# A change to a kernel

A Trainium2 kernel in raw Bass. Each change is traced through the code before it is run; then its result is given, and at the end why.

## The inputs

From the reference program:

~~~python
D_MODEL = 2048
BATCH = 1
SEQ = 256
DEPTH = 1
CHUNK = 64
Q_BLOCK = 128
ROPE_THETA = 10000.0
EPS = 1e-6
NEG = -1e30
A_HEADS = 8
A_QK_DIM = 64
A_V_DIM = 2 * A_QK_DIM
A_WIDTH = A_HEADS * A_V_DIM
B_HEADS = 16
B_KV_HEADS = 4
B_HEAD_DIM = 64
B_WIDTH = B_HEADS * B_HEAD_DIM
B_KV_WIDTH = B_KV_HEADS * B_HEAD_DIM
WINDOW = 128
WINDOW_CHUNKS = WINDOW // CHUNK
D_FF = 5632
CONV_WIDTH = 3
IN_SIZES = (A_HEADS * 2 * A_QK_DIM, A_HEADS * 2 * A_QK_DIM, A_WIDTH,
            B_WIDTH, B_KV_WIDTH, B_KV_WIDTH, D_MODEL, D_MODEL)
IN_WIDTH = sum(IN_SIZES)
N_MOD = 6
kernel_name = "hybrid_diffattn_swa_convffn_block"
_drawn_inputs = setup_inputs
def setup_inputs(seed: int = 0) -> dict:
    key = jax.random.key(seed)
    ks = jax.random.split(key, 24)
    L, D = DEPTH, D_MODEL
    f32 = jnp.float32
    def nrm(k, shape, s):
        return jax.random.normal(k, shape, f32) * s
    return {
        "x": nrm(ks[0], (BATCH, SEQ, D), 1.0),
        "c": nrm(ks[1], (BATCH, D), 1.0),
        "w_mod": nrm(ks[2], (L, D, N_MOD * D), 0.5 * D ** -0.5),
        "b_mod": nrm(ks[3], (L, N_MOD * D), 0.01),
        "g_pre_mix": 1.0 + nrm(ks[4], (L, D), 0.05),
        "g_post_mix": 1.0 + nrm(ks[5], (L, D), 0.05),
        "w_in": nrm(ks[6], (L, D, IN_WIDTH), D ** -0.5),
        "lambda_q1": nrm(ks[7], (L, A_QK_DIM), 0.1),
        "lambda_k1": nrm(ks[8], (L, A_QK_DIM), 0.1),
        "lambda_q2": nrm(ks[9], (L, A_QK_DIM), 0.1),
        "lambda_k2": nrm(ks[10], (L, A_QK_DIM), 0.1),
        "g_subln": 1.0 + nrm(ks[11], (L, A_V_DIM), 0.05),
        "w_proj_a": nrm(ks[12], (L, A_WIDTH, D), A_WIDTH ** -0.5),
        "w_proj_b": nrm(ks[13], (L, B_WIDTH, D), B_WIDTH ** -0.5),
        "sinks": nrm(ks[14], (L, B_HEADS), 0.5),
        "w_o": nrm(ks[15], (L, D, D), D ** -0.5),
        "g_pre_ffn": 1.0 + nrm(ks[16], (L, D), 0.05),
        "g_post_ffn": 1.0 + nrm(ks[17], (L, D), 0.05),
        "w_up": nrm(ks[18], (L, D, 2 * D_FF), D ** -0.5),
        "conv_w": nrm(ks[19], (L, CONV_WIDTH, 2 * D_FF), CONV_WIDTH ** -0.5),
        "conv_b": nrm(ks[20], (L, 2 * D_FF), 0.01),
        "w_down": nrm(ks[21], (L, D_FF, D), D_FF ** -0.5),
    }
def setup_inputs(seed=0):
    import zlib
    import numpy as np
    out = dict(_drawn_inputs(seed))
    spreads = {}
    factors = {'b_mod': 3.306,
     'g_pre_mix': 3.949,
     'g_post_mix': 3.579,
     'lambda_q1': 46.32,
     'lambda_k1': 64.0,
     'lambda_q2': 32.69,
     'lambda_k2': 50.164,
     'g_subln': 3.69,
     'sinks': 64.0,
     'g_pre_ffn': 2.965,
     'g_post_ffn': 4.076,
     'conv_b': 8.0}
    for name, (base, spread) in spreads.items():
        noise = np.random.default_rng([zlib.crc32(name.encode()), seed]).standard_normal(out[name].shape)
        drawn = base * np.exp(spread * noise) if base else spread * noise
        out[name] = __import__('jax').numpy.asarray(drawn.astype(out[name].dtype))
    for name, factor in factors.items():
        out[name] = (out[name] * factor).astype(out[name].dtype)
    return out
~~~

## The kernel

This version passes the check below. Parts that the changes do not touch are left out, as marked.

~~~python
from contextlib import ExitStack
import numpy as np
import concourse.bass as bass
from concourse import mybir
from concourse.bass import ds
ALU = mybir.AluOpType
ACT = mybir.ActivationFunctionType
AX = mybir.AxisListType
F32 = mybir.dt.float32
F32R = mybir.dt.float32r
BF16 = mybir.dt.bfloat16
P = 128
D = 2048
S = 256
# ... lines 15 to 19 left out
QA, KA, VA, QB, KB, VB, GA, GB = 0, 1024, 2048, 3072, 4096, 4352, 4608, 6656
# ... lines 21 to 33 left out
RAW = 4
HL = 2
NBLK = 4
W_K2048, W_K1024, W_DOWN = 8, 4, KF // 2
MU = 256
MU_A = 512
# ... lines 40 to 47 stand in the diff
E_AT, PT_AT, STAGE_AT = 0, 1536, 2688
Y_AT, YF_AT = 768, 1536
VEC_AT, LAM_AT = 1536, 2304
XN_AT, NORM_AT, SQ_AT = 512, 1536, 2688
CONV_AT, GELU_AT, U_AT, Z_AT, ZSQ_AT = 0, 1024, 1536, 1536, 2560
SCRATCH = 3712
class Tally:
    def __init__(self, sem):
        self.sem, self.k, self.step = sem, 0, None
# ... lines 57 to 67 left out
def build(nc, x, c, w_mod, b_mod, g_pre_mix, g_post_mix, w_in, lq1, lk1, lq2, lk2, g_subln,
          w_proj_a, w_proj_b, sinks, w_o, g_pre_ffn, g_post_ffn, w_up, conv_w, conv_b, w_down,
          identity_in, cos_in, sin_in, mask_q_in, mask_k_in, out):
    with ExitStack() as ctx:
        def sb(name, shape, dt=F32):
            return ctx.enter_context(nc.sbuf_tensor(name, shape, dt))
        def sem(name):
            return ctx.enter_context(nc.semaphore(name))
        raw = sb("raw", [P, RAW, 1024])
        w_hi = sb("w_hi", [P, HL, 2, 512], F32R)
        w_lo = sb("w_lo", [P, HL, 2, 512], F32R)
# ... lines 79 to 92 left out
        acc = sb("acc", [P, 2, MU])
# ... lines 94 to 102 left out
        def at(name, offset, shape, dt=F32):
            return nc.alloc_sbuf_tensor_at(name, shape, dt, offset=base + offset)
        KB1 = 1024
        x_tok = at("x_tok", 0, [P, NT, D])
        rot = at("rot", 0, [P, 26, S])
        sig = at("sig", 0, [P, 2 * KD, S])
        q_raw = at("q_raw", 32 * KB1, [P, 26, S])
        y_ab = at("y_ab", 32 * KB1, [P, 16, 2 * S], F32R)
        y_t = at("y_t", 32 * KB1, [P, KD, S])
        v_tok = at("v_tok", 64 * KB1, [P, NT, 1280])
        mask_f = at("mask_f", 64 * KB1, [2, 128 + 768])
        qk = at("qk", 74 * KB1, [P, 26, S])
        k_dup = at("k_dup", 100 * KB1, [P, B_KV_HEADS, S])
# ... lines 116 to 122 stand in the diff
        psum = ctx.enter_context(nc.psum_tensor("psum", [P, 8, 512], F32))
        def scr(off, *shape):
            n = int(np.prod(shape))
            v = scratch[:, off:off + n]
            if len(shape) == 2:
                v = v.rearrange("p (a b) -> p a b", a=shape[0])
            return v
        cos_t, sin_t = scr(0, S), scr(S, S)
# ... lines 131 to 137 stand in the diff
        block_done = sem("block_done")
        block_free = sem("block_free")
        mac_step = sem("mac_step")
        acc_joined = sem("acc_joined")
        mod_summed = sem("mod_summed")
        mod_kept = sem("mod_kept")
        s_vec, s_x, s_const, s_att_in = sem("s_vec"), sem("s_x"), sem("s_const"), sem("s_att_in")
        s_ones, s_c = sem("s_ones"), sem("s_c")
        s_vec_tr, s_vec_kept, s_silu, s_sig = sem("s_vec_tr"), sem("s_vec_kept"), sem("s_silu"), sem("s_sig")
        s_xtr, s_xt = sem("s_xtr"), sem("s_xt")
        sq_ready, sq_used = sem("sq_ready"), sem("sq_used")
        s_mean, s_root, s_rstd = sem("s_mean"), sem("s_root"), sem("s_rstd")
        norm_f, norm_hi, h_ready = sem("norm_f"), sem("norm_hi"), sem("h_ready")
        v_chain = sem("v_chain")
        s_lam_in, s_lam = sem("s_lam_in"), sem("s_lam")
        qk_cos, rot_done, rope_done, dup_done, staged = (sem("qk_cos"), sem("rot_done"), sem("rope_done"),
                                                         sem("dup_done"), sem("staged"))
        s_scores, s_nmax, s_exp, s_es_in, s_es = sem("s_scores"), sem("s_nmax"), sem("s_exp"), sem("s_es_in"), sem("s_es")
        s_comb, s_ptr, s_pt, s_pv = sem("s_comb"), sem("s_ptr"), sem("s_pt"), sem("s_pv")
        s_ssq, s_split, s_sqrt, s_y, s_ytr, y_ready = (sem("s_ssq"), sem("s_split"), sem("s_sqrt"), sem("s_y"),
                                                       sem("s_ytr"), sem("y_ready"))
        sq_joined = sem("sq_joined")
        summed = sem("summed")
        s_gate, merged = sem("s_gate"), sem("merged")
        conv_step, s_gelu, act_step, act_ready = sem("conv_step"), sem("s_gelu"), sem("act_step"), sem("act_ready")
        z_ready, z_tr, z_kept = sem("z_ready"), sem("z_tr"), sem("z_kept")
# ... lines 164 to 170 stand in the diff
                  ("down", 2, 44, 2, "W" * 44, 0)]
# ... lines 172 to 180 stand in the diff
            pos[name] = dict(w=w, g=g, r=r, m=m, its=its, ws=ws, gs=gs, pat=pat, us=us, used=w - g)
            w, g, r, m = w + its * ws, g + its * gs, r + its * len(pat), m + its * us
        UNITS = m
        assert (UNITS + MU_SHIFT) * MU == N_MOD * D
        def spots(pat):
            return [p for p, kind in enumerate(pat) if kind == "W"] + [len(pat), len(pat) + 1]
        def per_token(v):
# ... lines 188 to 193 stand in the diff
        mod_v = w_mod[0].rearrange("(q k p) n -> q p k n", p=P, k=4)
        mod_a = w_mod[0].rearrange("(q k p) n -> q p k n", p=P, k=2)
        in_v = w_in[0].rearrange("(q k p) n -> q p k n", p=P, k=2)
        pa_v = w_proj_a[0].rearrange("(q k p) n -> q p k n", p=P, k=2)
        pb_v = w_proj_b[0].rearrange("(q k p) n -> q p k n", p=P, k=2)
        wo_v = w_o[0].rearrange("(q k p) n -> q p k n", p=P, k=2)
        up_v = w_up[0].rearrange("(q k p) n -> q p k n", p=P, k=2)
# ... lines 201 to 206 stand in the diff
        def raw_m(j):
            return raw[:, j].rearrange("p (k n) -> p k n", k=4)
        @block.sync
        def _(sp):
            def slot_free(st, i, p, before=None):
                q, n = pos[st], i
                if p < RAW and before:
                    q = pos[before]
                    n = q["its"]
                back = len(q["pat"]) if p < RAW else 0
                seen = q["pat"][:p - RAW + 1 + back]
                us, ws = (q["us"], q["ws"]) if back else (0, 0)
                if seen[-1] == "M":
                    sp.wait_ge(mac_step, 16 * (q["m"] - us) + 16 * q["us"] * n + 4 * seen.count("M"))
                else:
                    sp.wait_ge(lo_ready, CREDIT + q["w"] - ws + q["ws"] * n + seen.count("W"))
            def load_m(m, quarter, j):
                sp.dma_start(raw_m(j), mod_v[quarter][:, :, ds(MU * (m + MU_SHIFT), MU)]).then_inc(landed[j], 32)
            def stage(st, i, sources, before=None):
                q = pos[st]
                for p, kind in enumerate(q["pat"]):
                    slot_free(st, i, p, before)
                    k = q["pat"][:p].count(kind)
                    if kind == "M":
                        load_m(q["m"] + q["us"] * i + k // 4, k % 4, p % RAW)
                        continue
                    parts = sources(i, k)
                    for n, part in enumerate(parts):
                        dst = raw_w(p % RAW) if len(parts) == 1 else raw_w(p % RAW)[:, :, 256 * n:256 * n + 256]
                        sp.dma_start(dst, part).then_inc(landed[p % RAW], 32 // len(parts))
# ... lines 237 to 243 stand in the diff
                load_a(0, k, k % RAW_A)
            def load_next(i, first):
                for p, kind in enumerate(WITH_NEXT):
# ... lines 247 to 272 stand in the diff
                stage("gate", i, cols(in_v, GA))
            with loop(sp, 4) as i:
                stage("proj", i, lambda i, n: [(pa_v if n < 4 else pb_v)[n % 4][:, :, ds(512 * i, 512)]])
            with loop(sp, 4) as i:
                stage("wo", i, cols(wo_v, 0))
            def up(first):
                return lambda i, n: [up_v[n][:, :, ds(256 * (i + first), 256)],
                                     up_v[n][:, :, ds(D_FF + 256 * (i + first), 256)]]
            stage("up0", 0, up(0))
# ... lines 282 to 286 left out
            with loop(sp, 2) as i:
                stage("down", i, lambda i, n: [dn_v[n % W_DOWN][:, :, ds(1024 * i + 512 * (n // W_DOWN), 512)]])
            for t in range(NT):
                for half in range(2):
                    sp.wait_ge(s_fin, 2 * t + half + 1)
                    sp.dma_start(out[0].rearrange("(t p) d -> t p d", p=P)[t][:, 1024 * half:1024 * half + 1024],
                                 z_tok[:, t, 1024 * half:1024 * half + 1024]).then_inc(s_out, 16)
            sp.wait_ge(s_out, 32 * NT)
        @block.gpsimd
# ... lines 296 to 302 stand in the diff
                pool.tensor_tensor(xn[:, 2 * j:2 * j + 2, :], xt[:, 2 * j:2 * j + 2, :], per_token(rstd), ALU.mult).then_inc(s_xn, 1)
            def rest_h(i):
                for k in range(2):
                    pool.wait_ge(norm_hi, 2 * i + k + 1)
# ... lines 307 to 333 stand in the diff
            for src in (0, 64):
                for dst in (0, 64):
                    pool.dma_start(k_dup[dst:dst + 64].rearrange("p (a b) s -> p a b s", b=2)[:, :, src // 64, :],
                                   qk[src:src + 64, 24:26, :]).then_inc(dup_done, 16)
            pool.wait_ge(rope_done, 13)
            pool.wait_ge(dup_done, 64)
            with loop(pool, 4) as i:
                for half in range(2):
                    h = 2 * i + half
                    pool.wait_ge(s_scores, ONE + 2 * h)
# ... lines 344 to 348 left out
            with loop(pool, 4) as i:
                a, b, m = scr(0, 4, S), scr(1024, 4, S), scr(2048, 4, S)
                hi = h_hl[:, ds(4 * i, 4), 0:S]
                for grp, v in enumerate((a, b)):
                    pool.wait_ge(s_gate, 2 * i + grp + 1)
                    pool.wait_ge(block_free, NBLK + 4 * (pos["proj"]["g"] + grp) + 8 * i + 4)
                    pool.tensor_tensor(v, v, sig[:, ds(16 * grp + 4 * i, 4), :], ALU.mult).then_inc(merged, 1)
# ... lines 356 to 367 left out
            with loop(pool, 3) as i:
                pool.wait_ge(block_free, NBLK + 4 * pos["wo"]["g"] + 4 * i + 4)
                join_squares(SQ_AT, 2 * i + 1)
            pool.wait_ge(s_rstd, 2)
            for n, j in enumerate(range(X_DVE, KD // 2)):
                yv, xv = y_t[:, 2 * j:2 * j + 2, :], xt[:, 2 * j:2 * j + 2, :]
                pool.tensor_tensor(yv, yv, per_token(rstd), ALU.mult).then_inc(x_pool, 1)
# ... lines 375 to 380 left out
            with loop(pool, KF // 2) as i:
# ... lines 382 to 385 left out
                pool.tensor_tensor(f, f, v, ALU.mult).then_inc(act_step, 1)
# ... lines 387 to 394 left out
        def _(act):
# ... lines 396 to 411 left out
            for k, v in enumerate((lq1, lk1, lq2, lk2)):
                act.dma_start(lam_rows[:, k, :], v.partition_broadcast(P) if v.shape[0] != 1 else v.broadcast_to([P, 64])).then_inc(s_att_in, 16)
            act.dma_start(sink[:, :], sinks.broadcast_to([P, B_HEADS])).then_inc(s_att_in, 16)
# ... lines 415 to 418 left out
            for q in range(8):
                act.wait_ge(s_xtr, q + 1)
                act.activation(xt[:, 2 * q:2 * q + 2, :].rearrange("p a s -> p (a s)"), psum[:, q % 4, :],
                               ACT.Copy).then_inc(s_xt, 1)
# ... lines 423 to 442 left out
            def keep_mod(m, at=None, blocks=2):
                act.wait_ge(mod_summed, m + 3)
                for b in range(blocks):
                    col = ds((2 * (m + MU_SHIFT) if at is None else at) + b, 1)
                    last = act.activation(mod_t[:, col], psum[:, 4, b:b + 1], ACT.Identity, bias=bmod_t[:, col])
                last.then_inc(mod_kept, 1)
# ... lines 449 to 451 left out
            def h_a(i, between):
                act.wait_ge(mod_kept, ONE + 2 * i + 2)
# ... lines 454 to 461 left out
                           2 * i + k, k)
                    if k == 0:
                        between()
            def blk(st, i, grp, b):
# ... lines 466 to 483 stand in the diff
                act.wait_ge(landed[0], 32 * (pos["in3"]["r"] // RAW + 1))
# ... lines 485 to 497 stand in the diff
            keep_a(0, 1)
            act.wait_ge(s_lam_in, 1)
            h_a(0, lambda: round_next(0, 0))
            act.activation(lam[:, 2:4], lam[:, 0:2], ACT.Exp).then_inc(s_lam, 1)
            with loop(act, CHUNKS - 1, 1) as i:
                with_next(i, lambda: round_next(i, 0))
            with_next(CHUNKS - 1, round_in3)
            def round_w(st, i, t):
# ... lines 506 to 508 left out
                act.wait_ge(landed[p % RAW], 32 * (q["r"] // RAW + p // RAW + 1) + 32 * (len(q["pat"]) // RAW) * i)
                grp, s = divmod(t, per)
                if s == 1:
                    act.wait_ge(block_done, ONE + 4 * (q["g"] + grp) + 4 * q["gs"] * i)
                else:
                    act.wait_ge(slot_used, q["used"] + (q["ws"] - q["gs"]) * i + grp * (per - 1) + max(s - 1, 0))
                act.activation(w_hi[:, t % HL], raw_w(p % RAW), ACT.Copy).then_inc(hi_ready, 1)
            def group(st, i, evacuate, grp=0, last=False, first=2, mid=None):
                q = pos[st]
                per = q["ws"] // q["gs"]
                for t in range(grp * per + first, grp * per + per):
                    round_w(st, i, t)
                    if mid and t == grp * per + 2:
                        mid()
                if not last:
                    round_w(st, i, grp * per + per)
                for b in range(NBLK):
                    evacuate(b)
                if not last:
# ... lines 528 to 546 stand in the diff
                act.activation(dst, psum[:, b, 0:256], ACT.Copy).then_inc(block_free, 1)
            group("kv", 0, take_kv)
            with loop(act, 2) as i:
                def take_va(b):
                    if b < NT:
                        blk("va", i, 0, b)
                        act.activation(v_tok[:, b, ds(512 * i, 512)], psum[:, b, :], ACT.Copy).then_inc(block_free, 1 if b == 0 else 3)
                group("va", i, take_va)
            act.wait_ge(rope_done, 13)
            with loop(act, 8) as i:
                round_w("gate", i, 2)
                for pair in range(2):
                    act.wait_ge(s_nmax, 2 * i + pair + 1)
                    for qt in range(NT):
                        lo, n = (0, 128) if qt == 0 else (128, 256)
                        for j in range(2):
                            col = 4 * pair + 2 * qt + j
# ... lines 564 to 574 left out
                for k in range(3):
                    act.wait_ge(s_ptr, 3 * i + k + 1)
                    act.activation(scr(PT_AT, 3, 384)[:, k], psum[:, 4 + k, 0:384], ACT.Copy).then_inc(s_pt, 1)
# ... lines 578 to 590 left out
                for b in range(NBLK):
                    blk("gate", i, 0, b)
                    act.activation(sig[:, ds(4 * i + b, 1), :].rearrange("p a s -> p (a s)"), psum[:, b, 0:S],
                                   ACT.Copy).then_inc(block_free, 1)
                round_w("gate", i, 9)
                keep_mod(pos["gate"]["m"] + i)
            act.wait_ge(block_free, NBLK + 4 * pos["proj"]["g"])
            with loop(act, 4) as i:
                for grp in range(2):
                    def take_proj(b):
# ... lines 601 to 603 left out
                        act.activation(scr(1024 * grp, 4, S)[:, b], psum[:, b, 0:S], ACT.Copy).then_inc(block_free, 1)
# ... lines 605 to 646 left out
            def up(st, i, first, t0=2):
                n = pos[st]["g"] - pos["up0"]["g"]
                def take_u(b):
                    if b == 0:
                        act.wait_ge(act_ready, ONE + n + i)
# ... lines 652 to 654 left out
                    act.activation(scr(CONV_AT, 4, S)[:, b], psum[:, b, 0:S], ACT.Identity,
                                   scale=conv_t[:, 2, ds(ch, 1)], bias=conv_t[:, 3, ds(ch, 1)]).then_inc(block_free, 1)
# ... lines 657 to 664 left out
            def take_z(i, grp, b):
                n = 2 * i + grp
                blk("down", i, grp, b)
                if b == 0:
                    act.wait_ge(z_tr, ONE + n)
                act.activation(scr(Z_AT, 4, S)[:, b], psum[:, b, 0:S], ACT.Copy, scale=gain[:, 3, ds(4 * n + b, 1)])
                act.activation(scr(ZSQ_AT, 4, S)[:, b], psum[:, b, 0:S], ACT.Square).then_inc(block_free, 1)
# ... lines 672 to 679 left out
        def _(dve):
# ... lines 681 to 693 left out
            def mac(m, kt, w_rows, a, spare):
                scalar = silu_c[:, kt:kt + 1]
                if kt == 0:
                    dve.wait_ge(mod_summed, m + spare)
                if kt < 2:
                    dve.tensor_scalar(a[:, kt], w_rows, scalar, None, ALU.mult).then_inc(mac_step, 1)
                else:
                    dve.wait_ge(mac_step, 16 * m + kt - 1)
                    dve.scalar_tensor_tensor(a[:, kt % 2], w_rows, scalar, a[:, kt % 2],
                                             ALU.mult, ALU.add).then_inc(mac_step, 1)
            def mean(n):
                dve.tensor_scalar(rstd[:, :], psum[:, 5, 0:S], 1.0 / D, EPS, ALU.mult, ALU.add).then_inc(s_mean, 1)
                dve.wait_ge(s_root, n + 1)
# ... lines 707 to 713 stand in the diff
                eighth(0, k, k % RAW_A, 32 * (k // RAW_A + 1))
            dve.wait_ge(s_vec_tr, 2)
            mean(0)
            dve.wait_ge(s_vec_tr, 3)
# ... lines 718 to 721 left out
            dve.tensor_scalar(g_sub[:, :], vec_t[:, 80:81], 1.0 - LAMBDA_INIT, None, ALU.mult)
            for k in range(STATS_AT, 16):
                eighth(0, k, k % RAW_A, 32 * (k // RAW_A + 1))
            dve.wait_ge(s_att_in, 16 * 5)
            link(dve.tensor_tensor(lam_rows[:, 0:4:2, :], lam_rows[:, 0:4:2, :], lam_rows[:, 1:4:2, :], ALU.mult))
            dve.tensor_reduce(lam[:, 0:2], lam_rows[:, 0:4:2, :], AX.X, ALU.add).then_inc(s_lam_in, 1)
            dve.tensor_scalar(neg_sink[:, :], sink[:, :], -1.0, None, ALU.mult)
            dve.wait_ge(s_const, 64)
# ... lines 730 to 746 stand in the diff
                dve.tensor_tensor(w_lo[:, t % HL], raw_w(spots(q["pat"])[t] % RAW), w_hi[:, t % HL].bitcast(F32),
                                  ALU.subtract).then_inc(lo_ready, 1)
            def unit(st, i, k):
# ... lines 750 to 756 stand in the diff
                    dve.wait_ge(mac_step, 16 * (q["m"] + i + k // 4) + 16)
                    dve.tensor_tensor(a[:, 0], a[:, 0], a[:, 1], ALU.add).then_inc(acc_joined, 1)
            def weights(st, i, first, last, after=None):
                us = pos[st]["us"]
                for t in range(first, last + 1):
                    if us and t % 2 == 0:
                        unit(st, i, 4 * (us - 1) + t // 2 - 1)
                    rest_w(st, i, t)
                    if after:
                        after(t)
            for t in range(HL):
                dve.wait_ge(hi_ready, pos["in3"]["w"] + t + 1)
                dve.tensor_tensor(w_lo[:, t], raw_w(t), w_hi[:, t].bitcast(F32), ALU.subtract).then_inc(lo_ready, 1)
# ... lines 770 to 788 stand in the diff
                if t not in times:
                    return
# ... lines 791 to 804 stand in the diff
                weights("gate", i, 2, 2)
                for pair in range(2):
                    dve.wait_ge(s_scores, ONE + 2 * i + pair + 1)
                    for qt in range(NT):
# ... lines 809 to 813 left out
                    if pair == 0:
                        dve.tensor_scalar(small[:, NB:NB + 4], small[:, NMAX:NMAX + 4], SCALE, None, ALU.mult).then_inc(s_nmax, 1)
# ... lines 816 to 852 left out
                dve.tensor_scalar(small[:, SPL + 2:SPL + 4], small[:, SS + 2:SS + 4], 1.0 / A_V_DIM, 2.0 ** -40,
                                  ALU.mult, ALU.max).then_inc(s_split, 1)
# ... lines 855 to 863 left out
                for qt in range(NT):
                    o = 256 * qt
                    dve.tensor_scalar(y[:, qt, 0:128], psum[:, 7, o:o + 128], small[:, RR + qt:RR + qt + 1], None, ALU.mult)
                    for k in range(2):
                        lo = 128 + 64 * k
                        col = REC + 4 + 2 * qt + k
# ... lines 870 to 976 left out
        def _(pe):
# ... lines 978 to 1008 left out
            def mod_sum(m, a=acc):
                pe.wait_ge(acc_joined, m - A_UNITS + 1)
                pe.wait_ge(mod_kept, ONE + m)
                for b in range(MU // P):
                    last = pe.matmul(psum[:, 4, b:b + 1], a[:, 0, 128 * b:128 * b + 128], ones[:, 0:1], start=True, stop=True)
                last.then_inc(mod_summed, 1)
            def mod_sum_a(i, part):
                m = 2 * i + part
                pe.wait_ge(mac_step, 16 * m + 16)
                pe.wait_ge(mod_kept, ONE + m)
                for b in range(MU_A // P):
                    for k in range(2):
                        last = pe.matmul(psum[:, 4, b:b + 1], acc_a[:, part, k, 128 * b:128 * b + 128], ones[:, 0:1],
                                         start=(k == 0), stop=(k == 1))
                last.then_inc(mod_summed, 1)
            mod_sum_a(0, 0)
            mod_sum_a(0, 1)
            def slot_wait(sem_, st, i, s, credit=0):
                q = pos[st]
                pe.wait_ge(sem_, credit + q["w"] + q["ws"] * i + s + 1)
            def features(st, i, rhs, banks=range(NBLK), slots=W_K2048, grp=0, need=None, after=None, chunk_rows=2):
                q = pos[st]
                g4 = 4 * (q["g"] + grp) + 4 * q["gs"] * i
                for s in range(slots):
                    t = grp * slots + s
                    h = t % HL
                    slot_wait(hi_ready, st, i, t)
                    if need:
                        need(s)
                    def mm(b, k, part):
                        kt = 2 * s + k
                        wv = w_lo if part == 2 else w_hi
                        x_at = S if part == 1 else 0
                        return pe.matmul(psum[:, b, 0:S], wv[:, h, k, 128 * b:128 * b + 128],
                                         rhs(kt)[:, x_at:x_at + S], start=(s == 0 and k == 0 and part == 0),
                                         stop=(s == slots - 1 and k == 1 and part == 2))
                    if s < slots - 1:
                        for b in banks:
                            if s == 0:
                                pe.wait_ge(block_free, g4 + b + 1)
                            for k in range(2):
                                for part in (0, 1):
                                    mm(b, k, part)
                        slot_wait(lo_ready, st, i, t, CREDIT)
                        for b in banks:
                            for k in range(2):
                                last = mm(b, k, 2)
                        last.then_inc(slot_used, 1)
                    else:
                        slot_wait(lo_ready, st, i, t, CREDIT)
                        for b in banks:
                            for k in range(2):
                                for part in (0, 1, 2):
                                    last = mm(b, k, part)
                            last.then_inc(block_done, 1)
                    if after:
                        after(s)
            def h_rows(kt):
                return h_hl[:, kt, :]
            def mod_after(st, i, at=7):
# ... lines 1069 to 1085 stand in the diff
                for s in range(W_K2048):
                    h = s % HL
                    def mm_tokens(t, k, part):
                        kt, x_at = 2 * s + k, (S if part == 1 else 0) + 128 * t
                        wv = w_lo if part == 2 else w_hi
# ... lines 1091 to 1098 left out
                    slot_wait(hi_ready, st, i, s)
                    if s == 0:
                        pe.wait_ge(block_free, g4 + NBLK)
# ... lines 1102 to 1105 left out
                    slot_wait(lo_ready, st, i, s, CREDIT)
                    for n_job, (mm, b) in enumerate(jobs):
                        for k in range(2):
                            last = mm(b, k, 2)
                        if s == 7:
                            last.then_inc(block_done, 1 if kb or n_job == 0 else 3)
                    if s < 7:
                        last.then_inc(slot_used, 1)
# ... lines 1114 to 1130 left out
            def gate_after(i):
                def after(s):
                    if s == 0:
                        pe.wait_ge(staged, i + 1)
                        pe.wait_ge(mod_kept, ONE + pos["gate"]["m"] + i)
                        scores(i, 0)
                        pe.wait_ge(y_ready, ONE + 2 * i)
# ... lines 1138 to 1147 left out
                    elif s == 5:
                        pe.wait_ge(s_pt, 3 * i + 3)
                        for qt in range(NT):
                            for k, (n, col, out_at) in enumerate(((128, i * 128, 0), (64, None, 128), (64, None, 192))):
                                if col is None:
                                    col = 1024 + (i // 2) * 64
# ... lines 1154 to 1185 left out
            for i in range(4):
                def after(s, i=i):
# ... lines 1188 to 1196 left out
            features("up0", 0, h_rows, need=lambda s: pe.wait_ge(h_ready, H_CREDIT + 12 + s + 1),
                     after=lambda s: mod_sum(first_m + 1, acc_a[:, 1, :, 0:MU]) if s == 1 else
# ... lines 1199 to 1228 left out
            def down_after(g):
                def after(s):
# ... lines 1231 to 1245 left out
def constants():
# ... lines 1247 to 1256 left out
    for half in range(2):
        for qt in range(NT):
            qc = 2 * qt + half
            for k in range(128 if qt == 0 else 256):
                kc = k // CHUNK
                col = k if qt == 0 else 128 + k
# ... lines 1263 to 1281 left out
~~~

## The check

Each version is built for the chip and then run in the instruction-level simulator with its race detector on. The run must end, and the outputs must be finite and agree with the reference within bounds. A version can fail by a data race, a semaphore race, a deadlock, NaN or inf, wrong values, a read of memory that it has not written, or a refusal by the build. The simulator fills memory that was never written with NaN and refuses most reads of bytes that still belong to an earlier tile.

## Change 1, to the kernel above

~~~diff
--- before.py
+++ after.py
@@ -40,8 +40,10 @@
 WITH_MOD = "WWMWWMWWMWWM"
 WITH_THREE = "WWMMMMMMMMMWWMWWMWWM"
 PLAIN = "WWWWWWWW"
-WITH_NEXT = "MMW" * 8
-CHUNKS, RAW_A = 4, 8
+PARTS = 6
+WITH_NEXT = "MWMWMWM" * 4
+WITH_LAST = "WWMMWMWMWMWMWMWMWMWMWMWM"
+CHUNKS, RAW_A = 4, 7
 CREDIT = RAW
 H_CREDIT = 2
 ONE = 1
@@ -116,7 +118,7 @@
         acc_a = at("acc_a", 74 * KB1, [P, 2, 2, MU_A])
         xn = at("xn", 82 * KB1, [P, KD, S])
         part_sum = at("part_sum", 16 * KB1, [P, 2, 4, S])
-        raw_more = [at(f"raw_more{k}", o * KB1, [P, 1024]) for k, o in enumerate((24, 28, 58, 98))]
+        raw_more = [at(f"raw_more{k}", o * KB1, [P, 1024]) for k, o in enumerate((24, 28, 58))]
         act_hl = at("act_hl", 0, [P, KF, 2 * S], F32R)
         x2_tok = nc.alloc_sbuf_tensor_at("x2_tok", [P, NT, D], F32, offset=h_at)
         z_tok = nc.alloc_sbuf_tensor_at("z_tok", [P, NT, D], F32, offset=h_at + 16 * KB1)
@@ -131,7 +133,8 @@
         vec_rows = scr(VEC_AT, 6, P)
         lam_rows = scr(LAM_AT, 4, 64)
         NMAX, NB, SUM, ES, REC, CL, SS, SPL, SQR, RR, WT = 0, 8, 16, 24, 28, 36, 40, 44, 48, 52, 56
-        landed = [sem(f"landed{j}") for j in range(RAW_A)]
+        landed = [sem(f"landed{j}") for j in range(RAW)]
+        landed_a = [sem(f"landed_a{j}") for j in range(RAW_A)]
         hi_ready = sem("hi_ready")
         lo_ready = sem("lo_ready")
         slot_used = sem("slot_used")
@@ -164,7 +167,7 @@
         s_x2tr, s_x2 = sem("s_x2tr"), sem("s_x2")
         s_fin, s_out = sem("s_fin"), sem("s_out")
         s_clamp, s_gain, s_xn, x_dve, x_pool = sem("s_clamp"), sem("s_gain"), sem("s_xn"), sem("x_dve"), sem("x_pool")
-        STAGES = [("in3", 1, 8, 4, WITH_MOD, 1), ("qb", 2, 8, 1, WITH_MOD, 1), ("kv", 1, 8, 1, WITH_MOD, 1),
+        STAGES = [("in3", 1, 2 * PARTS, PARTS, WITH_LAST, 3), ("kv", 1, 8, 1, WITH_MOD, 1),
                   ("va", 2, 8, 1, WITH_MOD, 1), ("gate", 8, 8, 1, WITH_MOD, 1), ("proj", 4, 8, 2, WITH_MOD, 1),
                   ("wo", 4, 8, 1, WITH_MOD, 1), ("up0", 1, 8, 1, WITH_THREE, 3), ("upm", 7, 8, 1, WITH_MOD, 1),
                   ("up", 14, 8, 1, PLAIN, 0),
@@ -172,9 +175,8 @@
         A_UNITS = 2 * D // MU_A
         MU_SHIFT = 2 * D // MU - A_UNITS
         pos = {}
-        pos["in"] = dict(w=0, g=0, its=CHUNKS - 1, ws=8, gs=4, pat=WITH_NEXT, us=0, used=0)
-        w, g = 8 * (CHUNKS - 1), 4 * (CHUNKS - 1)
-        r = (16 + (CHUNKS - 1) * len(WITH_NEXT)) // RAW_A * RAW
+        pos["in"] = dict(w=0, g=0, its=CHUNKS - 1, ws=2 * PARTS, gs=PARTS, pat=WITH_NEXT, us=0, used=0)
+        w, g, r = 2 * PARTS * (CHUNKS - 1), PARTS * (CHUNKS - 1), 0
         m = A_UNITS
         for name, its, ws, gs, pat, us in STAGES:
             assert r % RAW == 0 and len(pat) % RAW == 0
@@ -188,6 +190,8 @@
             return v[:, :].rearrange("p (a s) -> p a s", a=1).broadcast_to([P, 2, S])
         def norm_f32(k):
             return scr(NORM_AT, 2, 512)[:, k].rearrange("p (a s) -> p a s", a=2)
+        def next_spot(n):
+            return [p for p, kind in enumerate(WITH_NEXT) if kind == "W"][n]
         block = ctx.enter_context(nc.Block())
         def loop(e, end, first=0):
             return e.Fori(first, end)
@@ -201,6 +205,7 @@
         dn_v = w_down[0].rearrange("(q k p) n -> q p k n", p=P, k=2)
         def raw_w(j):
             return raw[:, j].rearrange("p (k n) -> p k n", k=2)
+        PART_COLS = [QA, QA + 512, KA, KA + 512, QB, QB + 512]
         def raw_a(j):
             v = raw[:, j] if j < RAW else raw_more[j - RAW][:, :]
             return v.rearrange("p (k n) -> p k n", k=2)
@@ -237,7 +242,7 @@
             def cols(view, first):
                 return lambda i, n: [view[n][:, :, ds(first + 512 * i, 512)]]
             def load_a(i, k, j):
-                sp.dma_start(raw_a(j), mod_a[k % 8][:, :, ds(D * (k // 8) + MU_A * i, MU_A)]).then_inc(landed[j], 32)
+                sp.dma_start(raw_a(j), mod_a[k % 8][:, :, ds(D * (k // 8) + MU_A * i, MU_A)]).then_inc(landed_a[j], 32)
             for k in range(16):
                 if k >= RAW_A:
                     sp.wait_ge(mac_step, 2 * (k - RAW_A + 1))
@@ -247,26 +252,25 @@
                     back = p - RAW_A + (0 if p >= RAW_A else len(WITH_NEXT))
                     mods, ws = WITH_NEXT[:back + 1].count("M"), WITH_NEXT[:back + 1].count("W")
                     if p < RAW_A and first:
-                        sp.wait_ge(mac_step, 2 * (8 + p + 1))
+                        sp.wait_ge(mac_step, 2 * (16 - RAW_A + p + 1))
                     elif WITH_NEXT[back] == "M":
                         sp.wait_ge(mac_step, 32 * i - (32 if p < RAW_A else 0) + 2 * mods)
                     else:
-                        sp.wait_ge(lo_ready, CREDIT + 8 * i - (16 if p < RAW_A else 8) + ws)
-                    n, j = WITH_NEXT[:p].count(kind), p % RAW_A
+                        sp.wait_ge(lo_ready, CREDIT + 2 * PARTS * (i - (2 if p < RAW_A else 1)) + ws)
+                    n, j = WITH_NEXT[:p].count(kind), (16 + p) % RAW_A
                     if kind == "M":
                         load_a(i, n, j)
                     else:
                         src = w_in[0].rearrange("(c k p) n -> c p k n", p=P, k=4)[ds(i - 1, 1)].rearrange("c p k n -> p (c k) n")
-                        sp.dma_start(raw_a(j), src[:, 2 * (n % 2):2 * (n % 2) + 2, 512 * (n // 2):512 * (n // 2) + 512]).then_inc(landed[j], 32)
+                        col = PART_COLS[n // 2]
+                        sp.dma_start(raw_a(j), src[:, 2 * (n % 2):2 * (n % 2) + 2, col:col + 512]).then_inc(landed_a[j], 32)
             load_next(1, True)
             with loop(sp, CHUNKS, 2) as i:
                 load_next(i, False)
             sp.wait_ge(mac_step, 16 * A_UNITS)
             sp.wait_ge(lo_ready, CREDIT + pos["in3"]["w"])
-            stage("in3", 0, lambda i, n: [in_v[6 + n % 2][:, :, 512 * (n // 2):512 * (n // 2) + 512]])
-            with loop(sp, 2) as i:
-                stage("qb", i, cols(in_v, QB))
-            stage("kv", 0, cols(in_v, KB))
+            stage("in3", 0, lambda i, n: [in_v[6 + n % 2][:, :, PART_COLS[n // 2]:PART_COLS[n // 2] + 512]])
+            stage("kv", 0, cols(in_v, KB), before="in3")
             with loop(sp, 2) as i:
                 stage("va", i, cols(in_v, VA))
             with loop(sp, 8) as i:
@@ -296,7 +300,7 @@
         def _(pool):
             pool.memset(ones[:, :], 1.0).then_inc(s_ones, 1)
             pool.wait_ge(s_xtr, 8)
-            for g in range(4):
+            for g in range(PARTS):
                 pool.memset(q_raw[:, 4 * g:4 * g + 4, :], 0.0).then_inc(summed, 1)
             pool.wait_ge(s_rstd, 1)
             for j in range(KD // 2):
@@ -307,27 +311,24 @@
                     pool.tensor_tensor(h_hl[:, ds(4 * i + 2 * k, 2), S:2 * S], norm_f32(k),
                                        h_hl[:, ds(4 * i + 2 * k, 2), 0:S].bitcast(F32), ALU.subtract).then_inc(h_ready, 1)
             def add_part(chunk, g):
-                pool.wait_ge(block_free, NBLK + 16 * chunk + 4 * g + 4)
-                pool.wait_ge(summed, 4 * chunk + g + 1)
+                pool.wait_ge(block_free, NBLK + 4 * PARTS * chunk + 4 * g + 4)
+                pool.wait_ge(summed, PARTS * chunk + g + 1)
                 v = q_raw[:, 4 * g:4 * g + 4, :]
                 pool.tensor_tensor(v, v, part_sum[:, g % 2], ALU.add).then_inc(summed, 1)
             rest_h(0)
             with loop(pool, CHUNKS, 1) as i:
-                for g in range(4):
+                for g in range(PARTS):
                     add_part(i - 1, g)
                 rest_h(i)
-            for g in range(4):
+            for g in range(PARTS):
                 add_part(CHUNKS - 1, g)
             def swap(first, n, group):
                 for a, b in ((0, 32), (32, 0), (64, 96), (96, 64)):
                     pool.dma_start(rot[a:a + 32, ds(first, n), :], q_raw[b:b + 32, ds(first, n), :]).then_inc(rot_done, 16)
                 pool.wait_ge(rot_done, 64 * group + 64)
-            pool.wait_ge(summed, 4 + 4 * CHUNKS)
-            with loop(pool, 4) as i:
+            pool.wait_ge(summed, PARTS * (1 + CHUNKS))
+            with loop(pool, PARTS) as i:
                 swap(4 * i, 4, i)
-            with loop(pool, 2) as i:
-                pool.wait_ge(block_free, NBLK + 4 * pos["qb"]["g"] + 4 * i + 4)
-                swap(16 + 4 * i, 4, i + 4)
             pool.wait_ge(block_free, NBLK + 4 * pos["kv"]["g"] + 4)
             swap(24, 2, 6)
             pool.wait_ge(rope_done, KB_PIECE + 1)
@@ -466,18 +467,18 @@
                 q = pos[st]
                 act.wait_ge(block_done, ONE + 4 * (q["g"] + grp) + 4 * q["gs"] * i + b + 1)
             def take_part(st, chunk, i, g):
-                act.wait_ge(summed, 4 * chunk + g + 3)
+                act.wait_ge(summed, PARTS * chunk + g + PARTS - 1)
                 for b in range(NBLK):
                     blk(st, i, g, b)
                     act.activation(part_sum[:, g % 2, b], psum[:, b, 0:S], ACT.Copy).then_inc(block_free, 1)
             def round_next(prev, n):
                 g, s = divmod(n, 2)
                 if s == 0 and g:
-                    act.wait_ge(slot_used, 4 * prev + g)
+                    act.wait_ge(slot_used, PARTS * prev + g)
                 else:
-                    act.wait_ge(block_done, ONE + 16 * prev + 4 * g)
-                p = 3 * n + 2
-                act.wait_ge(landed[p % RAW_A], 32 * (2 + p // RAW_A + 1) + 96 * prev)
+                    act.wait_ge(block_done, ONE + 4 * PARTS * prev + 4 * g)
+                p = 16 + next_spot(n)
+                act.wait_ge(landed_a[p % RAW_A], 32 * (p // RAW_A + 1) + 32 * (len(WITH_NEXT) // RAW_A) * prev)
                 act.activation(w_hi[:, s], raw_a(p % RAW_A), ACT.Copy).then_inc(hi_ready, 1)
             def round_in3():
                 act.wait_ge(block_done, ONE + 4 * pos["in3"]["g"])
@@ -485,13 +486,13 @@
                 act.activation(w_hi[:, 0], raw_w(0), ACT.Copy).then_inc(hi_ready, 1)
             def with_next(i, between):
                 prev = i - 1
-                for n in range(1, 8):
+                for n in range(1, 2 * PARTS):
                     round_next(prev, n)
                     if n % 2 == 0:
                         take_part("in", prev, prev, n // 2 - 1)
-                    if n == 5:
+                    if n == 9:
                         keep_a(i, 0)
-                take_part("in", prev, prev, 3)
+                take_part("in", prev, prev, PARTS - 1)
                 keep_a(i, 1)
                 h_a(i, between)
             keep_a(0, 0)
@@ -528,19 +529,6 @@
                     round_w(st, i, grp * per + per + 1)
                 if q["us"] and grp == q["gs"] - 1:
                     keep_mod(q["m"] + i + q["us"] - 1)
-            def raw_q(st, i, first):
-                def evacuate(b):
-                    blk(st, i, 0, b)
-                    act.activation(q_raw[:, ds(4 * i + first + b, 1), :].rearrange("p a s -> p (a s)"), psum[:, b, 0:S],
-                                   ACT.Copy).then_inc(block_free, 1)
-                group(st, i, evacuate)
-            act.wait_ge(landed[1], 32 * (pos["in3"]["r"] // RAW + 1))
-            act.activation(w_hi[:, 1], raw_w(1), ACT.Copy).then_inc(hi_ready, 1)
-            for g in range(4):
-                act_take = lambda b: take_part("in3", CHUNKS - 1, 0, g) if b == 0 else None
-                group("in3", 0, act_take, g)
-            with loop(act, 2) as i:
-                raw_q("qb", i, 16)
             def take_kv(b):
                 blk("kv", 0, 0, b)
                 dst = v_tok[:, b, 1024:1280] if b < 2 else q_raw[:, 24 + b - 2, :]
@@ -707,7 +695,7 @@
                 dve.reciprocal(rstd[:, :], rstd[:, :]).then_inc(s_rstd, 1)
                 dve.wait_ge(s_rstd, n + 1)
             def eighth(i, k, j, landed_at):
-                dve.wait_ge(landed[j], landed_at)
+                dve.wait_ge(landed_a[j], landed_at)
                 for n in range(2):
                     mac(2 * i + k // 8, 2 * (k % 8) + n, raw_a(j)[:, n], acc_a[:, k // 8], 1)
             for k in range(STATS_AT):
@@ -730,17 +718,17 @@
             dve.tensor_copy(mask_q[:, :], mask_f[:, 0:128])
             dve.tensor_copy(mask_k[:, :, :].rearrange("p a b -> p (a b)"), mask_f[:, 128:896])
             def rest_next(i, n):
-                dve.wait_ge(hi_ready, 8 * i - 8 + n + 1)
-                dve.tensor_tensor(w_lo[:, n % HL], raw_a((3 * n + 2) % RAW_A), w_hi[:, n % HL].bitcast(F32),
+                dve.wait_ge(hi_ready, 2 * PARTS * (i - 1) + n + 1)
+                dve.tensor_tensor(w_lo[:, n % HL], raw_a((16 + next_spot(n)) % RAW_A), w_hi[:, n % HL].bitcast(F32),
                                   ALU.subtract).then_inc(lo_ready, 1)
             with loop(dve, CHUNKS, 1) as i:
-                for n in range(8):
-                    for k in (2 * n, 2 * n + 1):
-                        p = 3 * n + k % 2
-                        eighth(i, k, p % RAW_A, 32 * (2 + p // RAW_A + 1 - 3) + 96 * i)
-                    if n:
+                for p, kind in enumerate(WITH_NEXT):
+                    n, q = WITH_NEXT[:p].count(kind), 16 + p
+                    if kind == "M":
+                        eighth(i, n, q % RAW_A, 32 * (q // RAW_A + 1) + 32 * (len(WITH_NEXT) // RAW_A) * (i - 1))
+                    elif n:
                         rest_next(i, n - 1)
-                rest_next(i, 7)
+                rest_next(i, 2 * PARTS - 1)
             def rest_w(st, i, t):
                 q = pos[st]
                 dve.wait_ge(hi_ready, q["w"] + q["ws"] * i + t + 1)
@@ -750,7 +738,10 @@
                 q = pos[st]
                 p = [p for p, kind in enumerate(q["pat"]) if kind == "M"][k]
                 dve.wait_ge(landed[p % RAW], 32 * (q["r"] // RAW + p // RAW + 1) + 32 * (len(q["pat"]) // RAW) * i)
-                a, spare = (acc, 2) if q["us"] == 1 else (acc_a[:, k // 4, :, 0:MU], 2 - k // 4) if k < 8 else (acc, 0)
+                if st == "in3":
+                    a, spare = ((acc, 0), (acc_a[:, 0, :, 0:MU], 0), (acc, 1))[k // 4]
+                else:
+                    a, spare = (acc, 2) if q["us"] == 1 else (acc_a[:, k // 4, :, 0:MU], 2 - k // 4) if k < 8 else (acc, 0)
                 for n in range(4):
                     mac(q["m"] + i + k // 4, 4 * (k % 4) + n, raw_m(p % RAW)[:, n], a, spare)
                 if k % 4 == 3:
@@ -770,19 +761,16 @@
             dve.wait_ge(s_lam, 1)
             link(dve.tensor_tensor(lam[:, 4:5], lam[:, 3:4], lam[:, 2:3], ALU.subtract))
             link(dve.tensor_scalar(lam[:, 4:5], lam[:, 4:5], LAMBDA_INIT, None, ALU.subtract))
-            weights("in3", 0, 2, 9)
+            for t in range(2, 2 * PARTS + 2):
+                if t <= 2 * PARTS:
+                    for k in ((0, 1) if t == 2 else (t - 1,)):
+                        unit("in3", 0, k)
+                rest_w("in3", 0, t)
             cos_b = cos_t.rearrange("p (a s) -> p a s", a=1)
             sin_b = sin_t.rearrange("p (a s) -> p a s", a=1)
-            def times_cos(st, i, first):
-                dve.wait_ge(block_free, NBLK + 4 * (pos[st]["g"] + 1) + 4 * i)
-                dve.tensor_tensor(qk[:, ds(4 * i + first, 4), :], q_raw[:, ds(4 * i + first, 4), :],
-                                  cos_b.broadcast_to([P, 4, S]), ALU.mult).then_inc(qk_cos, 1)
-            with loop(dve, 2) as i:
-                weights("qb", i, 2, 9)
-                times_cos("qb", i, 16)
-                dve.wait_ge(summed, 4 + 4 * CHUNKS)
-                dve.tensor_tensor(qk[:, ds(8 * i, 8), :], q_raw[:, ds(8 * i, 8), :], cos_b.broadcast_to([P, 8, S]), ALU.mult).then_inc(qk_cos, 2)
-            dve.wait_ge(qk_cos, 6)
+            def times_cos(first, n):
+                dve.tensor_tensor(qk[:, first:first + n, :], q_raw[:, first:first + n, :],
+                                  cos_b.broadcast_to([P, n, S]), ALU.mult).then_inc(qk_cos, 1)
             pieces = [0, 2, 4, 6, 8, 10, 24, 12, 14, 16, 18, 20, 22]
             assert pieces.index(24) == KB_PIECE
             def rope(times, first, t):
@@ -791,14 +779,23 @@
                 n = first + times.index(t)
                 b = pieces[n]
                 dve.wait_ge(rot_done, 64 * 7 if b == 24 else 64 * (b // 4 + 1))
+                dve.wait_ge(qk_cos, (1, 2, 4, 3)[b // 8])
                 link(dve.tensor_tensor(rot[:, b:b + 2, :], rot[:, b:b + 2, :], sin_b.broadcast_to([P, 2, S]), ALU.mult))
                 dve.tensor_tensor(qk[:, b:b + 2, :], qk[:, b:b + 2, :], rot[:, b:b + 2, :], ALU.add).then_inc(rope_done, 1)
-            weights("kv", 0, 2, 9, lambda t: rope((3, 5, 7, 8, 9), 0, t))
+            def in_kv(t):
+                if t in (2, 3):
+                    dve.wait_ge(summed, PARTS * (1 + CHUNKS))
+                    times_cos(8 * (t - 2), 8)
+                rope((5, 7, 9), 0, t)
+            def in_va(t):
+                if t == 2:
+                    times_cos(16, 8)
+                rope((3, 5, 7, 9), 3, t)
+            weights("kv", 0, 2, 9, in_kv)
             dve.wait_ge(block_free, NBLK + 4 * (pos["kv"]["g"] + 1))
-            dve.tensor_tensor(qk[:, 24:26, :], q_raw[:, 24:26, :], cos_b.broadcast_to([P, 2, S]), ALU.mult).then_inc(qk_cos, 1)
-            dve.wait_ge(qk_cos, 7)
-            weights("va", 0, 2, 9, lambda t: rope((3, 5, 7, 9), 5, t))
-            weights("va", 1, 2, 9, lambda t: rope((3, 4, 5, 6), 9, t))
+            times_cos(24, 2)
+            weights("va", 0, 2, 9, in_va)
+            weights("va", 1, 2, 9, lambda t: rope((2, 3, 4, 5, 6, 7), 7, t))
             LINKS = 13
             with loop(dve, 8) as i:
                 chain.enter(i, LINKS)
@@ -1069,17 +1066,19 @@
                 return lambda s: mod_sum(pos[st]["m"] + i) if s == at else None
             with loop(pe, CHUNKS, 1) as i:
                 prev = i - 1
-                for g in range(4):
+                for g in range(PARTS):
                     features("in", prev, lambda kt: h_hl[:, ds(4 * prev + kt, 1), :].rearrange("p a s -> p (a s)"), slots=2, grp=g,
                              need=lambda s: pe.wait_ge(h_ready, H_CREDIT + 2 * prev + s + 1))
-                    if g % 2:
-                        mod_sum_a(i, g // 2)
-            for g in range(4):
+                    if g in (3, 5):
+                        mod_sum_a(i, g // 2 - 1)
+            for g in range(PARTS):
                 features("in3", 0, lambda kt: h_rows(12 + kt), slots=2, grp=g,
                          need=lambda s: pe.wait_ge(h_ready, H_CREDIT + 6 + s + 1))
-            mod_sum(pos["in3"]["m"])
-            with loop(pe, 2) as i:
-                features("qb", i, h_rows, after=mod_after("qb", i))
+                if g == 1:
+                    mod_sum(pos["in3"]["m"])
+                elif g == 3:
+                    mod_sum(pos["in3"]["m"] + 1, acc_a[:, 0, :, 0:MU])
+            mod_sum(pos["in3"]["m"] + 2)
             def tokens(st, i, col0, n, kb=False):
                 q = pos[st]
                 g4 = 4 * q["g"] + 4 * i
~~~

### Trace

1. The diff, in order.
   - Constants: `PARTS = 6`, a new `WITH_NEXT` of 28, a new `WITH_LAST` of 24, and `RAW_A` 8 to 7.
   - `raw_more` loses the tensor at 98 KiB. `landed` is split into `landed[4]` and `landed_a[7]`.
   - `STAGES`: "in3" takes 12 weights, 6 groups and 3 units; "qb" goes. `pos["in"]` becomes ws=12, gs=6, and r starts at 0.
   - New `next_spot` and `PART_COLS`.
   - sync: `load_a` and `load_next` use `landed_a`; "in3" has new columns; "kv" gets `before="in3"`.
   - gpsimd: 6 memsets, 6 `add_part` per chunk, 6 swaps in one loop.
   - scalar: new counts in `take_part`, `round_next` and `with_next`. A block of 13 lines is removed, with `raw_q`, the rounding of w_hi slot 1, the four "in3" groups and the "qb" loop.
   - vector: `landed_a`, `rest_next`, `unit` for "in3", an explicit "in3" loop, `times_cos` moved from the "qb" loop into "kv" and "va".
   - tensor: 6 groups per chunk, 6 for "in3", three `mod_sum` calls, "qb" gone.

2. Patterns and positions. `WITH_NEXT` is (M W M W M W M)*4: 16 M, 12 W, length 28 = 4*7. `WITH_LAST` has 12 W and 12 M, length 24, so both asserts on RAW hold. "in3": w = 12*3 = 36, g = 18, r = 0, m = 8, used = 18. "kv": w = 48, g = 24, r = 24, m = 11, used = 24. Units before were 1+2 for "in3" and "qb"; now 3, so the UNITS assert is unchanged.

3. Does the 7-slot ring reuse a slot too early? The first 16 eighths take k%7, and next position p takes (16+p)%7. For p=0 the slot is 2, last held by k=9. The wait is `2 * (16 - RAW_A + p + 1)` = 20 mac steps, which is k=9 finished. Later p<7 look at back = p+21 of the previous trip: for i=2, p=1, `WITH_NEXT[22]` is W, with ws = 10, and the wait is CREDIT + 12*0 + 10. That is the tenth residual of trip 1, the reader of that slot. It closes.

4. Landed values. `landed_a[q % 7]` with q=16+p: p=0 gives 32*(16//7+1) = 96, and slot 2 has had k=2, k=9 and this load. Per trip each slot gains 4*32 = 128, matching `32 * (len(WITH_NEXT) // RAW_A)`. Each load waits for its slot's reader, so two loads on one semaphore are not in flight together. "in3" starts on fresh `landed`: `round_in3` waits `landed[0]` at 32. Correct.

5. Memory. q_raw[0:24] spans 32 to 56 KiB; raw_more[2] sits at 58 KiB, beyond all 26 blocks of q_raw. part_sum is 16 to 24 KiB, raw_more[0] begins at 24 KiB. rot[16:24] overlays part_sum, but swaps come after `summed` reaches 6*5 = 30, after the last add. No overlap fault appears.

6. Chunk loop, first trip (prev=0). PE group g, slots 0 and 1: block_done grows by 4 and slot_used by 1 per group. `round_next(0,2)` waits slot_used 1; `round_next(0,3)` waits block_done 1+4. `take_part` for g waits summed 6*chunk+g+5: six memsets plus g-1 adds, so the buffer g%2 was consumed by add g-2. Sound.

7. Could `keep_a(i, 0)` at n=9 block the circle? It needs PE's `mod_sum_a(i, 0)` after g=3, which needs residual n=7 and eight eighths. DVE does the eighth M at p=13 and residual 7 at the W of p=19; hi for n=7 precedes n=9. PE moves, so ACT moves. On trip 3 (prev=2), `round_next` for n=11 brings hi_ready to 36, and lo_ready reaches CREDIT+36, satisfying sync before "in3".

8. sync "in3", p<4, without `before`: p=0 sees pat[20]=W, waiting lo_ready 4+36-12+11 = 39, already past. p=1 sees M, mac_step 16*5+4*11 = 124, below the 128 already awaited. The slots RAW 0..3 load, and `landed[0]` and `landed[1]` arrive.

9. ACT after the chunk loop. `with_next(CHUNKS - 1, round_in3)` calls `round_in3`, which copies `raw_w(0)` into `w_hi[:, 0]` and raises hi_ready to 37. What follows it? `round_w` and `group` are only definitions. Next came the removed lines: the wait on `landed[1]` with `act.activation(w_hi[:, 1], raw_w(1), ...)`, and the `group("in3", 0, act_take, g)` calls. Are they re-added anywhere? The hunk is -528,19 +529,6: three context lines, thirteen deletions, three context lines. The next hunk is -707 +695, offset -12, which is the earlier +1 minus 13, so no addition stands elsewhere between. The lines left out between `def round_w` and its wait are three and lie inside that function, which needs `q`, `per` and `p`. The next ACT action is `group("kv", 0, take_kv)`.

10. PE in "in3", g=0, s=0: `slot_wait(hi_ready, ...)` needs 36+0+1 = 37, met. DVE's `for t in range(HL)`, t=0, waits hi_ready 37 and makes the residual; t=1 waits 38. PE finishes s=0: slot_used reaches 18+1 = 19. At s=1 it waits hi_ready 38.

11. Can ACT's "kv" code supply 38? `group("kv")` starts at t=2: `round_w("kv", 0, 2)` has grp=0, s=2. Its landed wait is for a "kv" tile: spot 3 of WITH_MOD, 32*(24//4+0+1) = 224 on `landed[3]`. Reaching that needs six "in3" loads into slot 3, and slot 3's first tile is an M, freed by DVE's `unit("in3", ...)`, which lies after DVE's stuck wait for 38. Sync is held as well: at p=4 it waits for lo_ready 4+36+1 = 41, met by t=0, then at p=5 for lo_ready 42, which is t=1. So `landed[3]` stops at 32. Even were it passed, slot_used must reach 24+0+1 = 25 against 19.

12. Circle: ACT waits landed[3] 224, sync waits lo_ready 42, DVE waits hi_ready 38, PE waits hi_ready 38, and only ACT increments hi_ready. Pool waits block_free for the part 0 add of the last chunk, whose `take_part("in3", ...)` call is gone too. No engine can advance.

13. Rest, briefly. DVE's `unit("in3", 0, k)` for k 0..11 has matching PE `mod_sum` calls, but `keep_mod` for those units also lived in the removed `group("in3")` calls. `qk_cos` waits (1, 2, 4, 3)[b//8] fit increments in the order 0-7, 8-15, 24-25 after "kv", 16-23 in "va"; since 16-23 is issued in `in_va` after `times_cos(24, 2)`, 24-25 is the third and 16-23 the fourth, while the tuple gives b//8=2 the value 4 and b=24 the value 3. Right.

14. Weighing: ring, counts and layout of the chunk phase hold. The "in3" weights past the first are never rounded and the group results never taken, on every schedule. Nothing met earlier is a race or a refusal in the printed lines. The run is expected to stop at the start of "in3" with all engines waiting.

Verdict before the run: it deadlocks (chance of passing: 3 in 100).

### Result

The version deadlocked.

~~~text
DeadlockException: Deadlock detected!
simulate(): machine quiescent with 8 timeline(s) still parked — deadlock:
  Core 0: SP waits for DVE, DVE waits for ACT, ACT waits for SP.
  The program has branches, so an instruction said to be still to come may never run.
  Core 0: SP is stuck at I-404 (DMACopy, kernel.py:229): lo_ready (Sem112) is 41 and must be >= 42. DVE I-4304 (TensorTensor, kernel.py:760) would add 1, but DVE is stuck at it; 170 more instructions would add to it.
  Core 0: DVE is stuck at I-4304 (TensorTensor, kernel.py:760): hi_ready (Sem111) is 37 and must be >= 38. ACT I-2625 (Activation, kernel.py:516) would add 1, but comes 1 instruction after I-2624, where ACT is stuck; 149 more instructions would add to it.
  Core 0: ACT is stuck at I-2624 (EventSemaphore, just before kernel.py:516): landed3 (Sem103) is 32 and must be >= 224. SP I-408 (DMACopy, kernel.py:229) would add 32, but comes 2 instructions after I-404, where SP is stuck; 50 more instructions would add to it.
  Core 0: PL is stuck at I-1714 (EventSemaphore, just before kernel.py:317): block_free (Sem115) is 76 and must be >= 80. ACT I-2645 (Activation, kernel.py:535) would add 1, but comes 14 instructions after I-2624, where ACT is stuck; 49 more instructions would add to it.
  Core 0: PE is stuck at I-6577 (EventSemaphore, just before kernel.py:1039): hi_ready (Sem111) is 37 and must be >= 38. ACT I-2625 (Activation, kernel.py:516) would add 1, but comes 1 instruction after I-2624, where ACT is stuck; 149 more instructio
~~~

## Trying a fix

Steps 9 to 12 found it: DVE and PE hold at `hi_ready` 37 of 38, SP at `lo_ready` 41 of 42, ACT at `landed3` 32 of 224. ACT must regain the `w_hi[:, 1]` rounding, six "in3" groups and, by step 13, `keep_mod` for the first two units. The PE line is cut.

~~~diff
--- before.py
+++ after.py
@@ -530,4 +530,11 @@
                 if q["us"] and grp == q["gs"] - 1:
                     keep_mod(q["m"] + i + q["us"] - 1)
+            act.wait_ge(landed[1], 32 * (pos["in3"]["r"] // RAW + 1))
+            act.activation(w_hi[:, 1], raw_w(1), ACT.Copy).then_inc(hi_ready, 1)
+            for g in range(PARTS):
+                act_take = lambda b: take_part("in3", CHUNKS - 1, 0, g) if b == 0 else None
+                group("in3", 0, act_take, g)
+                if g in (1, 3):
+                    keep_mod(pos["in3"]["m"] + g // 2)
             def take_kv(b):
                 blk("kv", 0, 0, b)
~~~

ACT now supplies `hi_ready` 38 and rounds tiles 2 to 13 from the spots DVE subtracts; tile 12 waits `landed[0]` at 224, filled by the first "kv" load. `keep_mod` of units 8 and 9 follows groups 1 and 3, where PE sums them, and `group` keeps unit 10. The risk is a fault in the moved rope work or a left-out overlay, never reached before. The printed counts agree, so a pass is likelier. Chance of passing: 85 in 100.

The patched version passed the check.

The pass confirms the restored scalar work and the count of three kept units. It cures the fault; no wait is loosened. Six groups, three units and the shared "in3" stage stay, and no extra order is added. The `keep_mod` lines were not tested alone, and the patched version was not run on a chip. That `round_w` takes each tile from the spot that DVE subtracts rests on lines 506 to 508, which are left out; the pass supports it. No other printed place shows the same omission.

## Why change 1 failed

The rule comes from the code: a `wait_ge` passes only if the increments that it counts are issued, and none of them may itself depend on that wait. Before the change the removed scalar block issued the scalar ones for "in3" after the first rounding, and `group` kept that stage's single unit. With three units, `group` keeps only the last, so two more `keep_mod` calls are due. A chip would hang too, since the Trainium skill's hang-debugging page lists unsatisfiable semaphore waits as a cause (not run).

The trace in hindsight. The verdict before the run was right, and by the real cause. Step 9 decided it, by showing from the hunk's counts that thirteen lines go and none return; steps 10 to 12 gave the values and the circle as reported. Step 13 is false in "`keep_mod` for those units also lived in the removed `group("in3")` calls": `group` keeps only `q["m"] + i + q["us"] - 1`, here unit 10, so units 8 and 9 had no call there and need the `keep_mod` lines of the patched version. Step 9 places the unprinted scalar lines inside `round_w`, an inference that the message supports. The pass of the patched version supports the ring, layout and rope counts in the simulator.

To carry over. When a change removes a block on one engine, list the semaphore increments and evacuations in that block and find who issues each in the new version. Count the per-unit calls against the new number of units as well.
